# A change to a kernel

A Trainium2 kernel in Tile. Each change is traced through the code before it is run; then its result is given, and at the end why.

## The inputs

From the reference program:

~~~python
D_MODEL = 2048
BATCH = 1
SEQ = 256
DEPTH = 1
RWKV_WIDTH = D_MODEL // 2
RWKV_HEAD_DIM = 64
RWKV_HEADS = RWKV_WIDTH // RWKV_HEAD_DIM
DECAY_LORA = max(32, int(round(1.8 * RWKV_WIDTH ** 0.5 / 32)) * 32)
AAA_LORA = max(32, int(round(1.8 * RWKV_WIDTH ** 0.5 / 32)) * 32)
GATE_LORA = max(32, int(round(0.6 * RWKV_WIDTH ** 0.8 / 32)) * 32)
RWKV_COLS = 3 * RWKV_WIDTH + DECAY_LORA + AAA_LORA + GATE_LORA
RWKV_SPLITS = (RWKV_WIDTH, 2 * RWKV_WIDTH, 3 * RWKV_WIDTH,
               3 * RWKV_WIDTH + DECAY_LORA, 3 * RWKV_WIDTH + DECAY_LORA + AAA_LORA)
GN_EPS = 64e-5
L2_EPS = 1e-12
POOL_WIDTH = D_MODEL // 2
POOL_WINDOWS = (2, 4, 8, 16)
POOL_GROUPS = len(POOL_WINDOWS)
POOL_GROUP_DIM = POOL_WIDTH // POOL_GROUPS
IN_COLS = RWKV_COLS + POOL_WIDTH + 2 * D_MODEL
IN_SPLITS = (RWKV_COLS, RWKV_COLS + POOL_WIDTH, RWKV_COLS + POOL_WIDTH + D_MODEL)
D_FF = int(math.ceil(8 * D_MODEL / 3 / 256)) * 256
MACARON_WEIGHT = 0.5
NORM_EPS = 1e-6
def setup_inputs(seed: int = 0) -> dict:
    key = jax.random.key(seed)
    ks = iter(jax.random.split(key, 40))
    L, D, W = DEPTH, D_MODEL, RWKV_WIDTH
    def nrm(shape, scale):
        return jax.random.normal(next(ks), shape, jnp.float32) * scale
    def gain(shape):
        return 1.0 + nrm(shape, 0.1)
    return {
        'x': nrm((BATCH, SEQ, D), 1.0),
        'ln_ffn1_pre': gain((L, D)),
        'ln_ffn1_post': gain((L, D)),
        'ffn1_gate': nrm((L, D, D_FF), D ** -0.5),
        'ffn1_up': nrm((L, D, D_FF), D ** -0.5),
        'ffn1_down': nrm((L, D_FF, D), D_FF ** -0.5),
        'ln_mix_pre': gain((L, D)),
        'ln_mix_post': gain((L, D)),
        'w_in': nrm((L, D, IN_COLS), D ** -0.5),
        'rwkv_mu': jax.random.uniform(next(ks), (L, RWKV_COLS), jnp.float32),
        'rwkv_w0': jax.random.uniform(next(ks), (L, W), jnp.float32, -6.0, -0.5),
        'rwkv_w2': nrm((L, DECAY_LORA, W), 0.1),
        'rwkv_a0': nrm((L, W), 0.3),
        'rwkv_a2': nrm((L, AAA_LORA, W), 0.1),
        'rwkv_g2': nrm((L, GATE_LORA, W), GATE_LORA ** -0.5),
        'rwkv_k_k': 0.85 + nrm((L, W), 0.1),
        'rwkv_k_a': gain((L, W)),
        'rwkv_r_k': nrm((L, RWKV_HEADS, RWKV_HEAD_DIM), 0.1),
        'rwkv_gn_w': gain((L, W)),
        'rwkv_gn_b': nrm((L, W), 0.01),
        'w_proj_a': nrm((L, W, D), W ** -0.5),
        'pool_w': nrm((L, POOL_GROUPS, POOL_GROUP_DIM, POOL_GROUP_DIM), POOL_GROUP_DIM ** -0.5),
        'pool_scale': gain((L, POOL_WIDTH)),
        'w_proj_b': nrm((L, POOL_WIDTH, D), POOL_WIDTH ** -0.5),
        'w_out': nrm((L, D, D), D ** -0.5),
        'ln_ffn2_pre': gain((L, D)),
        'ln_ffn2_post': gain((L, D)),
        'ffn2_gate': nrm((L, D, D_FF), D ** -0.5),
        'ffn2_up': nrm((L, D, D_FF), D ** -0.5),
        'ffn2_down': nrm((L, D_FF, D), D_FF ** -0.5),
    }
def setup_inputs(seed=0):
    import zlib
    import numpy as np
    out = dict(_drawn_inputs(seed))
    spreads = {}
    factors = {'rwkv_w2': 3.902, 'rwkv_gn_b': 8.0}
    for name, (base, spread) in spreads.items():
        noise = np.random.default_rng([zlib.crc32(name.encode()), seed]).standard_normal(out[name].shape)
        drawn = base * np.exp(spread * noise) if base else spread * noise
        out[name] = jnp.asarray(drawn.astype(out[name].dtype))
    for name, factor in factors.items():
        out[name] = (out[name] * factor).astype(out[name].dtype)
    return out
~~~

## The kernel

This version passes the check below. Parts that the changes do not touch are left out, as marked.

~~~python
# ... lines 1 to 3 stand in the diff
import concourse.tile as tile
from concourse import mybir
from concourse.masks import make_identity
F32 = mybir.dt.float32
F32R = mybir.dt.float32r
AF = mybir.ActivationFunctionType
ALU = mybir.AluOpType
AX = mybir.AxisListType
PSUM = bass.MemoryType.PSUM
P = 128
D = 2048
S = 256
DFF = 5632
NKD = D // P
NKF = DFF // P
W = 1024
NKW = W // P
HD = 64
C = 64
NCH = S // C
RCOLS = 3360
POOL_WINDOWS = (2, 4, 8, 16)
NORM_EPS = 1e-6
GN_EPS = 64e-5
DECAY_C = math.exp(-0.5)
# ... lines 29 to 35 stand in the diff
ROWS = [("ln_mix_pre", 16), ("ln_ffn2_pre", 16), ("mu", 26), ("w0", 8), ("a0", 8),
        ("k_k", 8), ("k_a", 8)]
ROWS2 = [("r_k", 8), ("gn_w", 8), ("gn_b", 8), ("pool_scale", 8)]
class Block:
    def __init__(s, tc, ctx):
        s.tc = tc
# ... lines 42 to 48 stand in the diff
        s.tp = E(tc.tile_pool(name="tp", bufs=TB))
        s.sp = E(tc.tile_pool(name="sp", bufs=4))
        s.dp = E(tc.tile_pool(name="dp", bufs=1, space=bass.MemoryType.DRAM))
        s.pm = E(tc.tile_pool(name="pm", bufs=4, space=PSUM))
        s.pt = E(tc.tile_pool(name="pt", bufs=4, space=PSUM))
        s.ident = s.const([P, P], "ident")
# ... lines 55 to 57 left out
    def nm(s, p):
        s.n += 1
        return f"{p}_{s.n}"
    def const(s, shape, name, dt=F32):
        return s.cp.tile(list(shape), dt, tag=name, name=name)
    def unit(s, shape=(P, 1024), dt=F32, p="u"):
        return s.up.tile(list(shape), dt, tag="u", name=s.nm(p))
    def tmp(s, p="t"):
        return s.tp.tile([P, 512], F32, tag="t", name=s.nm(p))
    def rtmp(s, p="r"):
        return s.tp.tile([P, 256], F32, tag="r", name=s.nm(p), bufs=4)
    def small(s, w, tag, bufs=4):
        return s.sp.tile([P, w], F32, tag=tag, name=s.nm(tag), bufs=bufs)
    def psum(s, p="pt"):
        return s.pt.tile([P, 512], F32, tag="pt", name=s.nm(p))
    def load_w(s, w, k0, nk, c0, cw, split=False):
        nc = s.nc
        out = []
        step = 1 if split else max(1, 1024 // cw)
        for j in range(k0, k0 + nk, step):
            n = min(step, k0 + nk - j)
            w32 = s.wp.tile([P, 1024], F32, tag="w32", name=s.nm("w32"), bufs=W32_BUFS)
            wH = s.wp.tile([P, 1024], F32R, tag="wH", name=s.nm("wH"), bufs=WS_BUFS)
            wL = s.wp.tile([P, 1024], F32R, tag="wL", name=s.nm("wL"), bufs=WS_BUFS)
            v, vH, vL = [t[:, :n * cw].rearrange("p (k c) -> p k c", k=n)
                         for t in (w32, wH, wL)]
            nc.sync.dma_start(out=v, in_=w[j * P:(j + n) * P, c0:c0 + cw]
                              .rearrange("(k p) c -> p k c", p=P))
            with s.tc.high_priority(offset=BOOST):
                nc.scalar.copy(vH, v)
                nc.vector.tensor_tensor(out=vL, in0=v, in1=vH.bitcast(F32), op=ALU.subtract)
            for i in range(n):
                out.append((j + i, vH[:, i], vL[:, i]))
        return out
    def mm3(s, ps, aH, aL, bH, bL, start, stop):
        nc = s.nc
        nc.tensor.matmul(ps, aH, bH, start=start, stop=False)
        nc.tensor.matmul(ps, aH, bL, start=False, stop=False)
        nc.tensor.matmul(ps, aL, bH, start=False, stop=stop)
    def gemm_tok(s, w, c0, at, KT, evac, lead=False, trail=False, first=False):
        pss = [s.pm.tile([P, 512], F32, tag="mm", name=s.nm("mm")) for _ in range(2)]
        def do(k, wH, wL, h):
            xH, xL = at(k)
            s.mm3(pss[h], xH[:, h * P:h * P + P], xL[:, h * P:h * P + P], wH, wL,
                  k == 0, k == KT - 1)
        k0 = 0
        while k0 < KT:
            nk = 4
            if lead and k0 == 0 or trail and k0 + STAG == KT:
                nk = STAG
            elif trail and KT - STAG - k0 < 4:
                nk = max(KT - STAG - k0, 2)
            nk = min(nk, KT - k0)
            stag = (lead and k0 == 0) or (trail and k0 + nk == KT)
            ws = []
            for k1 in range(k0, k0 + nk, 4):
                ws += s.load_w(w, k1, min(4, k0 + nk - k1), c0, 512, first and k1 == 0)
                if not stag:
                    for k, wH, wL in ws:
                        do(k, wH, wL, 0)
                        do(k, wH, wL, 1)
                    ws = []
            if stag:
                for h in range(2):
                    for k, wH, wL in ws:
                        do(k, wH, wL, h)
                    if k0 + nk == KT:
                        evac(h, pss[h])
            k0 += nk
        if not trail:
# ... lines 128 to 134 stand in the diff
            for i, c0 in enumerate(cols):
                for k, wH, wL in s.load_w(w, k0, k1 - k0, c0, 512):
                    xH, xL = at(k)
# ... lines 138 to 163 stand in the diff
        nc.vector.tensor_reduce(out=t, in_=ss, axis=AX.X, op=ALU.add)
        t2 = s.small(1, "rt2")
        nc.vector.tensor_scalar(out=t2, in0=t, scalar1=1.0 / n, scalar2=NORM_EPS,
                                op0=ALU.mult, op1=ALU.add)
        r = s.small(1, "rs", bufs=8)
# ... lines 169 to 176 left out
    def transpose_split(s, src, T, j, h, gT=None):
        nc = s.nc
        ps = s.psum("tr").rearrange("p (k t) -> p k t", k=4)
# ... lines 180 to 198 left out
        src = T1.rearrange("p (h k j c) -> p h k j c", h=2, k=4, j=4)
# ... lines 200 to 212 left out
        at = s.T_at(uT)
# ... lines 214 to 283 left out
    def setup_mixer(s, prm):
        nc = s.nc
        s.col = {}
# ... lines 287 to 312 left out
        omu = s.const([P, 27], "omu")
        nc.vector.tensor_scalar(out=omu, in0=s.col["mu"], scalar1=-1.0, scalar2=1.0,
                                op0=ALU.mult, op1=ALU.add)
        s.col["omu"] = omu
        oka = s.const([P, 8], "oka")
        nc.vector.tensor_scalar(out=oka, in0=s.col["k_a"], scalar1=-1.0, scalar2=1.0,
                                op0=ALU.mult, op1=ALU.add)
        s.col["oka"] = oka
        m = s.mask = s.const([P, 2, C], "mask")
        nc.gpsimd.memset(m, 1.0)
        for h in range(2):
            for q, op in ((0, ALU.is_gt), (1, ALU.is_ge)):
# ... lines 325 to 351 stand in the diff
        at = s.T_at(uT)
        s.rsb = s.const([P, S], "rsb")
        sgb0 = s.unit((P, 2, 512), F32, "sgb0")
        def ev_sig(dst):
            def ev(h, ps):
                nc.scalar.activation(out=dst(h), in_=ps, func=AF.Sigmoid, scale=rs[h])
            return ev
        GA, GB = RCOLS + W, RCOLS + W + D
        s.gemm_tok(w_in, GB, at, NKD, ev_sig(lambda h: sgb0[:, h]), lead=True)
        for h in range(2):
# ... lines 362 to 365 left out
            nc.scalar.copy(s.rsb[:, h * P:h * P + P], ps[:, :P])
        s.R = [s.unit(p="R") for _ in range(15)]
        for t in s.R:
            nc.gpsimd.memset(t[:, :1], 0.0)
        lz = s.unit((P, 4, S), F32, "lz")
# ... lines 371 to 431 stand in the diff
        mbs = {}
        def ev_pa(c):
            def ev(h, ps):
                if h == 0:
                    mbs[c] = s.unit((P, 2, 512), F32, "mb")
                    nc.gpsimd.dma_start(out=mbs[c], in_=msp[c])
                sg = sga[c][:, h]
                nc.vector.tensor_tensor(out=sg, in0=ps, in1=sg, op=ALU.mult)
# ... lines 440 to 489 stand in the diff
        col = lambda nme, i: s.col[nme][:, hf * 4 + i:hf * 4 + i + 1]
        u4 = (P, 4, S)
        hs = slice(hf * 512, hf * 512 + 512)
        cs = lambda i: slice(i * P, (i + 1) * P)
        def reg(n, *shape):
            t = s.R[n]
            if len(shape) == 2:
                return t.rearrange("p (a b) -> p a b", a=shape[0])
            if len(shape) == 3:
                return t.rearrange("p (a b c) -> p a b c", a=shape[0], b=shape[1])
            if len(shape) == 4:
                return t.rearrange("p (a b c d) -> p a b c d", a=shape[0], b=shape[1],
                                   c=shape[2])
            return t
        ch = lambda t: t.rearrange("p i (c t) -> p i c t", c=NCH)
        fl = lambda t: t.rearrange("p i t -> p (i t)")
        gr = lambda t: t.rearrange("p i (c t) -> p (i c) t", c=NCH)
        lw2 = s.R[12]
# ... lines 508 to 513 stand in the diff
                T.matmul(ps[:, i], lw2[:64, cs(2 * q + i)], lz[:64, 0], start=True, stop=True)
            for i in range(2):
                A.activation(out=sw[:, 2 * q + i], in_=ps[:, i], func=AF.Sigmoid,
                             bias=col("w0", 2 * q + i))
        a = reg(2, 4, S)
        for q in range(2):
# ... lines 520 to 522 left out
            for i in range(2):
                A.activation(out=a[:, 2 * q + i], in_=ps[:, i], func=AF.Sigmoid,
                             bias=col("a0", 2 * q + i))
        pc = reg(4, 4, S)
        for i in range(4):
            V.tensor_tensor_scan(out=pc[:, i], data0=s.smask, data1=sw[:, i], initial=0.0,
                                 op0=ALU.mult, op1=ALU.add)
        lam = reg(0, 4, S)
# ... lines 531 to 542 stand in the diff
                T.matmul(ps[:, h * 8 + 2 * i:h * 8 + 2 * i + 2], sq[:, i, h * P:h * P + P],
                         s.bones[:, 0:P:64], start=True, stop=True)
        n1 = s.small(16, "n1", bufs=2)
        V.tensor_scalar(out=n1, in0=ps[:, :16], scalar1=1e-24, scalar2=None, op0=ALU.max)
        n2 = s.small(16, "n2", bufs=2)
        G.tensor_tensor(out=n2, in0=n1, in1=s.mhalf, op=ALU.pow)
# ... lines 549 to 554 stand in the diff
                for h in range(2):
                    o = h * 512 + (2 * q + i) * P
                    T.transpose(ps[:, i, h * P:h * P + P], nbf[:, o:o + P], s.ident)
            V.tensor_tensor(out=kk[:, 2 * q:2 * q + 2], in0=kk[:, 2 * q:2 * q + 2], in1=ps,
# ... lines 559 to 566 stand in the diff
            V.scalar_tensor_tensor(out=qb[:, i], in0=r[:, i], scalar=col("r_k", i),
                                   in1=k2[:, i], op0=ALU.mult, op1=ALU.mult)
        lc = s.small(16, "lc", bufs=2)
# ... lines 570 to 604 stand in the diff
                g8 = lambda t, sl: t[R, :, :, sl].rearrange("p i c t -> p (i c) t")
                V.tensor_tensor(out=g8(BK[q], h), in0=gr(a[R, i2]), in1=gr(ilam[R, i2]),
                                op=ALU.mult)
                V.tensor_tensor(out=g8(BK[q], 1 - h), in0=gr(k2[R, i2]), in1=gr(ilam[R, i2]),
                                op=ALU.mult)
                aa = g8(AR[q][h], 0)
                V.scalar_tensor_tensor(out=aa[:, :, 1:], in0=gr(kk[R, i2])[:, :, 1:],
                                       scalar=-1.0, in1=gr(lam[R, i2])[:, :, :C - 1],
                                       op0=ALU.mult, op1=ALU.mult)
                V.tensor_scalar(out=aa[:, :, :1], in0=gr(kk[R, i2])[:, :, :1], scalar1=-1.0,
# ... lines 615 to 625 stand in the diff
                    for h, R in ((0, E), (1, O)):
                        T.matmul(pAs[h][:, c], bk[R, i, c], ar[h][R, i, c], start=True,
# ... lines 628 to 638 stand in the diff
                for c in range(NCH):
                    for h, R in ((0, E), (1, O)):
                        T.transpose(pBs[h][:, i, c],
                                    bk[R, i, c].rearrange("p j t -> p (j t)"),
# ... lines 643 to 687 stand in the diff
                R = slice(h * 64 + 32, h * 64 + 64)
                T.matmul(ps[h * 64:h * 64 + 32, g], m1[R, g], tt[R, g, 32:64],
# ... lines 690 to 698 stand in the diff
                    T.matmul(pu[R, i], AR[i // 2][h][:, i % 2, c, 0], ev[:, i, c],
                             start=True, stop=True)
            eo = ((c + 1) % 2) * 512
            ea_ = s.R[0][:, eo:eo + 512].rearrange("p (h i t) -> p h i t", h=2, i=4)
            G.tensor_copy(ea_[O, 0], EVs[O, :, c])
# ... lines 704 to 715 stand in the diff
                    for R, h in ((E, 0), (O, 1)):
                        T.matmul(pS[R, i], BKt[i // 2][:, i % 2, c, h], ea_[:, h, i],
                                 start=True, stop=True)
                st = s.rtmp("st").rearrange("p (i t) -> p i t", i=4)
# ... lines 720 to 742 left out
            V.tensor_reduce(out=s2, in_=ysq, axis=AX.X, op=ALU.add)
            V.tensor_scalar(out=s2, in0=s2, scalar1=1.0 / HD, scalar2=GN_EPS,
                            op0=ALU.mult, op1=ALU.add)
            s3 = s.small(4, "g3")
# ... lines 747 to 755 stand in the diff
                T.matmul(pg[:, i], g2[:, 0, cs(2 * q + i)], lz[:, 1], start=i == 0,
                         stop=False, skip_group_check=True)
# ... lines 758 to 763 stand in the diff
                    for R in (E, O):
                        T.matmul(pt[R, i, c * C:(c + 1) * C], yn[R, 2 * q + i, c],
                                 s.ident[R, R], start=True, stop=True)
            for i in range(2):
# ... lines 768 to 775 left out
def kernel_body(tc, x, ln_ffn1_pre, ln_ffn1_post, ffn1_gate, ffn1_up, ffn1_down,
# ... lines 777 to 781 left out
    prm = dict(w_in=w_in[0], mu=rwkv_mu[0], w0=rwkv_w0[0], w2=rwkv_w2[0], a0=rwkv_a0[0],
# ... lines 783 to 785 left out
               w_proj_a=w_proj_a[0], w_proj_b=w_proj_b[0], w_out=w_out[0],
# ... lines 787 to 798 left out
        ps = s.psum("pg1")
# ... lines 800 to 840 left out
def kernel(**inputs):
# ... lines 842 to 848 left out
    for name in _INS:
        a = _np.ascontiguousarray(inputs[name])
        arrays[f"in_{name}_dram"] = a
        args.append(nc.dram_tensor(f"in_{name}_dram", a.shape, _mybir.dt.from_np(a.dtype),
                                   kind="ExternalInput").ap())
    for i, (shape, dtype) in enumerate(_OUTS):
        dt = _mybir.dt.from_np(_np.dtype(dtype))
        args.append(nc.dram_tensor(f"out_{i}_dram", shape, dt, kind="ExternalOutput").ap())
# ... lines 857 to 861 left out
~~~

## The check

Each version is built for the chip and then run in the instruction-level simulator with its race detector on. The run must end, and the outputs must be finite and agree with the reference within bounds. A version can fail by a data race, a semaphore race, a deadlock, NaN or inf, wrong values, a read of memory that it has not written, or a refusal by the build. The simulator fills memory that was never written with NaN and refuses most reads of bytes that still belong to an earlier tile. Tile gives a tile its slot at its first write; tiles of one tag take their slots in the order in which the code first writes them, while other ready work may be reordered; a deadlock over slots is found when the kernel is built. The race detector takes semaphore waits and drains, with what follows from them, as order. Queue order serves between TensorE's matmuls and transposes, except in the row-tile case below; on another engine it does not order a compute instruction's write after an earlier compute instruction's read, whatever the distance. It also counts as data races, when nothing orders them, two engines on one PSUM bank and 32-partition quadrant, reads included; two matmuls from different row tiles of one tiling mode into one bank and quadrant; and two Pool instructions in which different Q7 cores both read or both write the same 16 partitions, the cores being counted from each operand's start partition. A wait on an engine's compute instruction covers its earlier compute instructions. Most reads of SBUF or PSUM bytes last written under another tensor's name are refused, padding included.

## Change 1, to the kernel above

~~~diff
--- before.py
+++ after.py
@@ -1,3 +1,4 @@
+import itertools
 import math
 from contextlib import ExitStack
 import concourse.bass as bass
@@ -29,7 +30,7 @@
 W32_BUFS = 4
 WS_BUFS = 5
 BOOST = 2000
-ORDER = "a0 p a1 b0 b1 b2 b3"
+MM, MC = 0.2265, 0.12
 NUNITS = 33
 STAG = 10
 TB = 4
@@ -42,7 +43,6 @@
         s.nc = nc = tc.nc
         E = ctx.enter_context
         s.n = 0
-        s.after = []
         s.cp = E(tc.tile_pool(name="cp", bufs=1))
         s.wp = E(tc.tile_pool(name="wp", bufs=3))
         s.up = E(tc.tile_pool(name="up", bufs=NUNITS))
@@ -128,7 +128,19 @@
             with s.tc.high_priority(offset=BOOST):
                 for h in range(2):
                     evac(h, pss[h])
-    def gemm_pair(s, w, cols, at, KT, kh, evacs):
+    def tok_g(s, w, c0, at, KT, evac):
+        pss = [s.pm.tile([P, 512], F32, tag="mm", name=s.nm("mm")) for _ in range(2)]
+        for k0 in range(0, KT, 4):
+            for k, wH, wL in s.load_w(w, k0, min(4, KT - k0), c0, 512):
+                xH, xL = at(k)
+                for h in range(2):
+                    s.mm3(pss[h], xH[:, h * P:h * P + P], xL[:, h * P:h * P + P], wH, wL,
+                          k == 0, k == KT - 1)
+                    yield 3 * MM
+        with s.tc.high_priority(offset=BOOST):
+            for h in range(2):
+                evac(h, pss[h])
+    def pair_g(s, w, cols, at, KT, kh, evacs):
         pss = [[s.pm.tile([P, 512], F32, tag="mm", name=s.nm("mm")) for _ in range(2)]
                for _ in cols]
         for k0, k1 in ((0, kh), (kh, KT)):
@@ -138,26 +150,29 @@
                     for h in range(2):
                         s.mm3(pss[i][h], xH[:, h * P:h * P + P], xL[:, h * P:h * P + P],
                               wH, wL, k == 0, k == KT - 1)
+                        yield 3 * MM
+            yield None
         for i in range(len(cols)):
             for h in range(2):
                 evacs[i](h, pss[i][h])
-    def gemm_ch(s, w, c0, cw, at, KT, evac, kstep):
+    def ch_g(s, w, c0, cw, at, KT, evac, kstep):
         blocks = [(b, min(P, cw - b)) for b in range(0, cw, P)]
-        pss = [s.pm.tile([P, 512], F32, tag="mm", name=s.nm("mc")) for _ in blocks]
+        banks = [s.pm.tile([P, 512], F32, tag="mm", name=s.nm("mc"))
+                 for _ in range(0, len(blocks), 2)]
         for k0 in range(0, KT, kstep):
             for k, wH, wL in s.load_w(w, k0, min(kstep, KT - k0), c0, cw):
                 xH, xL = at(k)
-                for (b, m), ps in zip(blocks, pss):
-                    o = ps[:m, :S]
+                for i, (b, m) in enumerate(blocks):
+                    o = banks[i // 2][:m, i % 2 * S:i % 2 * S + S]
                     h_, l_ = wH[:, b:b + m], wL[:, b:b + m]
-                    s.nc.tensor.matmul(o, h_, xH, start=k == 0, stop=False)
-                    s.nc.tensor.matmul(o, l_, xH, start=False, stop=False)
-                    s.nc.tensor.matmul(o, h_, xL, start=False, stop=k == KT - 1)
+                    one = k == 0 and i % 2 == 0
+                    for n, (lh, rh) in enumerate(((h_, xH), (l_, xH), (h_, xL))):
+                        s.nc.tensor.matmul(o, lh, rh, start=one and n == 0,
+                                           stop=k == KT - 1 and n == 2,
+                                           skip_group_check=True)
+                    yield 3 * MC
         with s.tc.high_priority(offset=BOOST):
-            for i, (b, m) in enumerate(blocks):
-                evac(i, pss[i][:m, :S])
-        while s.after:
-            s.after.pop()()
+            evac([bk.rearrange("p (i t) -> p i t", i=2) for bk in banks])
     def rstd(s, ss, n):
         nc = s.nc
         t = s.small(1, "rt")
@@ -325,27 +340,31 @@
                 a = m[h * 64:h * 64 + 64, q]
                 nc.gpsimd.affine_select(out=a, in_=a, compare_op=op, fill=0.0, base=0,
                                         pattern=[[1, C]], channel_multiplier=-1)
+        s.dup = s.const([P, 2], "dup")
+        nc.vector.tensor_reduce(out=s.dup, in_=s.ident.rearrange("p (b d g) -> p d b g", b=4, d=2),
+                                axis=AX.XY, op=ALU.add)
         s.bones = s.const([P, P], "bones")
         nc.gpsimd.memset(s.bones, 0.0)
         for h in range(2):
             nc.gpsimd.memset(s.bones[h * 64:h * 64 + 64, h * 64:h * 64 + 64], 1.0)
-        s.zi = 0
-        s.zb = [s.const([P, S + 16], f"zb{i}") for i in range(2)]
-        for z in s.zb:
-            nc.gpsimd.memset(z[:, :16], 0.0)
+        s.zb = s.const([P, 2, S + 16], "zb")
+        nc.gpsimd.memset(s.zb[:, :, :16], 0.0)
         s.rcp = s.const([P, 16], "rcp")
         for t in range(16):
             nc.gpsimd.memset(s.rcp[:, t:t + 1], 1.0 / (t + 1))
-    def shift(s, ps, m, mc, out):
-        nc = s.nc
-        z = s.tmp("z")[:m, :S]
-        nc.vector.tensor_tensor(out=z, in0=ps, in1=s.rsb[:m], op=ALU.mult)
-        zm = s.zb[s.zi % 2][:, 15:]
-        s.zi += 1
-        nc.scalar.activation(out=zm[:m, 1:], in_=z, func=AF.Copy,
-                             scale=s.col["mu"][:m, mc:mc + 1])
-        nc.vector.scalar_tensor_tensor(out=out, in0=z, scalar=s.col["omu"][:m, mc:mc + 1],
-                                       in1=zm[:m, :S], op0=ALU.mult, op1=ALU.add)
+    def shift(s, ps, m, mc, outs):
+        nc = s.nc
+        n = len(outs)
+        z = s.tmp("z").rearrange("p (i t) -> p i t", i=2)[:m, :n]
+        nc.vector.tensor_tensor(out=z, in0=ps, in1=s.rsb[:m].unsqueeze(1)
+                                .to_broadcast([m, n, S]), op=ALU.mult)
+        for i, out in enumerate(outs):
+            zm = s.zb[:m, i, 15:]
+            nc.scalar.activation(out=zm[:, 1:], in_=z[:, i], func=AF.Copy,
+                                 scale=s.col["mu"][:m, mc + i:mc + i + 1])
+            nc.vector.scalar_tensor_tensor(out=out, in0=z[:, i],
+                                           scalar=s.col["omu"][:m, mc + i:mc + i + 1],
+                                           in1=zm[:, :S], op0=ALU.mult, op1=ALU.add)
     def mixer(s, prm, uT, rs, resid, emit, gpost, reload):
         nc = s.nc
         w_in = prm["w_in"]
@@ -371,61 +390,53 @@
         s.smask = lz[:, 3]
         nc.gpsimd.memset(s.smask, 1.0)
         nc.gpsimd.memset(lz[:, 3, 0:S:C], 0.0)
-        def ev_l(i, ps):
-            m = ps.shape[0]
-            s.shift(ps, m, 24 + i, lz[:m, i])
-            if i == 0:
-                nc.scalar.activation(out=lz[:64, 0], in_=lz[:64, 0], func=AF.Tanh)
-            else:
-                nc.scalar.activation(out=lz[:m, i], in_=lz[:m, i], func=AF.Sigmoid)
-        s.gemm_ch(w_in, 3 * W, 288, at, NKD, ev_l, 4)
+        def ev_l(banks):
+            s.shift(banks[0], P, 24, [lz[:, 0], lz[:, 1]])
+            s.shift(banks[1][:32, :1], 32, 26, [lz[:32, 2]])
+            nc.scalar.activation(out=lz[:64, 0], in_=lz[:64, 0], func=AF.Tanh)
+            nc.scalar.activation(out=lz[:, 1], in_=lz[:, 1], func=AF.Sigmoid)
+            nc.scalar.activation(out=lz[:32, 2], in_=lz[:32, 2], func=AF.Sigmoid)
         yT = [[s.unit((P, 4, S), F32R, n_) for n_ in ("yH", "yL")] for _ in range(2)]
-        def branch_a(hf):
-            z = {}
+        z = [{}, {}]
+        def z_g(hf):
             for nme, zc in (("k", 1), ("v", 2), ("r", 0)):
-                z[nme] = s.unit((P, 4, S), F32, "z" + nme)
+                z[hf][nme] = s.unit((P, 4, S), F32, "z" + nme)
                 for b in range(2):
                     c0 = zc * W + hf * 512 + b * 256
-                    def ev_z(i, ps):
-                        s.shift(ps, P, c0 // P + i, z[nme][:, b * 2 + i])
-                    s.gemm_ch(w_in, c0, 256, at, NKD, ev_z, 8)
-            for t in yT[hf]:
-                nc.scalar.copy(t[:, 0, :1], s.ident[:, :1])
-            s.rwkv(hf, z["r"], z["k"], z["v"], lz, prm, *yT[hf])
+                    def ev_z(banks):
+                        s.shift(banks[0], P, c0 // P,
+                                [z[hf][nme][:, b * 2 + i] for i in range(2)])
+                    yield from s.ch_g(w_in, c0, 256, at, NKD, ev_z, 8)
+        def chain(hf):
+            yield from s.rwkv(hf, z[hf]["r"], z[hf]["k"], z[hf]["v"], lz, prm, *yT[hf])
         pT = []
         def at_b(k):
             return pT[k // 2][0][:, k % 2], pT[k // 2][1][:, k % 2]
         msp = s.dp.tile([4, P, 2, 512], F32, tag="msp", name="msp")
-        def branch_b(c):
+        def b_g(c):
             if c == 0:
                 sg = [sgb0[:, 0], sgb0[:, 1]]
             else:
                 sg = [s.tmp("sgb"), s.tmp("sgb")]
-                s.gemm_tok(w_in, GB + c * 512, at, NKD, ev_sig(lambda h: sg[h]))
+                yield from s.tok_g(w_in, GB + c * 512, at, NKD, ev_sig(lambda h: sg[h]))
             def ev_pb(h, ps):
                 nc.vector.tensor_tensor(out=sg[h], in0=ps, in1=sg[h], op=ALU.mult)
                 nc.gpsimd.dma_start(out=msp[c, :, h], in_=sg[h])
-            while s.after:
-                s.after.pop()()
-            s.gemm_tok(prm["w_proj_b"], c * 512, at_b, NKW, ev_pb)
-        for step in ORDER.split():
-            if step == "p":
-                mix = None
-                for g, win in enumerate(POOL_WINDOWS):
-                    nxt = s.pool_window(g, win, at, w_in)
-                    if g:
-                        pT.append(s.pool_mix(g - 1, mix, prm["pool_w"]))
-                    mix = nxt
-                s.after.append(lambda: pT.append(s.pool_mix(3, mix, prm["pool_w"])))
-            elif step[0] == "a":
-                branch_a(int(step[1]))
-            else:
-                branch_b(int(step[1]))
+            yield from s.tok_g(prm["w_proj_b"], c * 512, at_b, NKW, ev_pb)
+        def p_g():
+            mix = None
+            for g, win in enumerate(POOL_WINDOWS):
+                mxT = s.unit((P, 2, 2, S), F32R, "mxT")
+                yield from s.pool_window(g, win, at, w_in, mxT)
+                if g:
+                    yield from s.pool_mix(g - 1, mix, prm["pool_w"], pT)
+                mix = mxT
+            yield from s.pool_mix(3, mix, prm["pool_w"], pT)
         sga = []
-        for c in range(4):
+        def ga_g(c):
             sg = s.unit((P, 2, 512), F32, "sga")
             sga.append(sg)
-            s.gemm_tok(w_in, GA + c * 512, at, NKD, ev_sig(lambda h: sg[:, h]))
+            yield from s.tok_g(w_in, GA + c * 512, at, NKD, ev_sig(lambda h: sg[:, h]))
         def at_a(k):
             return yT[k // 4][0][:, k % 4], yT[k // 4][1][:, k % 4]
         mT = s.new_T(4)
@@ -440,50 +451,87 @@
                 nc.vector.tensor_tensor(out=sg, in0=sg, in1=mbs[c][:, h], op=ALU.add)
                 s.transpose_split(sg, mT, c, h)
             return ev
-        s.gemm_pair(prm["w_proj_a"], (0, 512), at_a, NKW, 4, (ev_pa(0), ev_pa(1)))
+        pair = s.pair_g(prm["w_proj_a"], (0, 512), at_a, NKW, 4, (ev_pa(0), ev_pa(1)))
+        def rest():
+            yield from p_g()
+            yield from b_g(0)
+            yield from b_g(1)
+            yield from z_g(1)
+        def rest1():
+            yield from b_g(2)
+            yield from b_g(3)
+            for c in range(4):
+                yield from ga_g(c)
+            for t in pair:
+                if t is None:
+                    return
+                yield t
+        def weave(steps, fill):
+            for need in steps:
+                while need > 0:
+                    t = next(fill, None)
+                    if t is None:
+                        break
+                    need -= t
+        with s.tc.manual_schedule(engines={mybir.EngineType.PE}):
+            for _ in s.ch_g(w_in, 3 * W, 288, at, NKD, ev_l, 4):
+                pass
+            for _ in z_g(0):
+                pass
+            for hf, fill in enumerate((rest(), rest1())):
+                weave(chain(hf), fill)
+                left = sum(fill)
+        for _ in pair:
+            pass
         for c in range(2, 4):
             s.gemm_tok(prm["w_proj_a"], c * 512, at_a, NKW, ev_pa(c))
         s.post(prm["w_out"], s.T_at(mT), NKD, gpost, 1.0, resid, emit, reload)
-    def pool_window(s, g, win, at, w_in):
-        nc = s.nc
-        mxT = s.unit((P, 2, 2, S), F32R, "mxT")
-        def ev_b(i, ps):
-            zp = s.zb[i]
-            nc.vector.tensor_tensor(out=zp[:, 16:], in0=ps, in1=s.rsb, op=ALU.mult)
-            cur = zp
-            st = 1
-            while st < win:
-                nx = s.tmp("pl")[:, :S + 16]
-                lo = 16 - (win - 2 * st)
-                nc.vector.tensor_tensor(out=nx[:, lo:], in0=cur[:, lo:],
-                                        in1=cur[:, lo - st:S + 16 - st], op=ALU.add)
-                cur = nx
-                st *= 2
-            n = win - 1
-            fx = s.small(16, "fx", bufs=2)[:, :n]
-            nc.vector.tensor_tensor(out=fx, in0=cur[:, 16:16 + n], in1=s.rcp[:, :n],
+    def pool_window(s, g, win, at, w_in, mxT):
+        nc = s.nc
+        def ev_b(banks):
+            nc.vector.tensor_tensor(out=s.zb[:, :, 16:], in0=banks[0],
+                                    in1=s.rsb.unsqueeze(1).to_broadcast([P, 2, S]),
                                     op=ALU.mult)
-            nc.vector.tensor_tensor(out=fx, in0=fx, in1=zp[:, 16:16 + n], op=ALU.subtract)
-            mx = cur[:, 16:]
-            nc.vector.scalar_tensor_tensor(out=mx, in0=mx, scalar=1.0 / win,
-                                           in1=zp[:, 16:], op0=ALU.mult, op1=ALU.subtract)
-            nc.vector.tensor_copy(mx[:, :n], fx)
-            nc.scalar.copy(mxT[:, 0, i], mx)
-            nc.vector.tensor_tensor(out=mxT[:, 1, i], in0=mx, in1=mxT[:, 0, i].bitcast(F32),
-                                    op=ALU.subtract)
-        s.gemm_ch(w_in, RCOLS + g * 256, 256, at, NKD, ev_b, 8)
-        return mxT
-    def pool_mix(s, g, mxT, pool_w):
+            for i in range(2):
+                zp = s.zb[:, i]
+                cur = zp
+                st = 1
+                while st < win:
+                    nx = s.tmp("pl")[:, :S + 16]
+                    lo = 16 - (win - 2 * st)
+                    nc.vector.tensor_tensor(out=nx[:, lo:], in0=cur[:, lo:],
+                                            in1=cur[:, lo - st:S + 16 - st], op=ALU.add)
+                    cur = nx
+                    st *= 2
+                n = win - 1
+                fx = s.small(16, "fx", bufs=2)[:, :n]
+                nc.vector.tensor_tensor(out=fx, in0=cur[:, 16:16 + n], in1=s.rcp[:, :n],
+                                        op=ALU.mult)
+                nc.vector.tensor_tensor(out=fx, in0=fx, in1=zp[:, 16:16 + n],
+                                        op=ALU.subtract)
+                mx = cur[:, 16:]
+                nc.vector.scalar_tensor_tensor(out=mx, in0=mx, scalar=1.0 / win,
+                                               in1=zp[:, 16:], op0=ALU.mult,
+                                               op1=ALU.subtract)
+                nc.vector.tensor_copy(mx[:, :n], fx)
+                nc.scalar.copy(mxT[:, 0, i], mx)
+                nc.vector.tensor_tensor(out=mxT[:, 1, i], in0=mx,
+                                        in1=mxT[:, 0, i].bitcast(F32), op=ALU.subtract)
+        yield from s.ch_g(w_in, RCOLS + g * 256, 256, at, NKD, ev_b, 8)
+    def pool_mix(s, g, mxT, pool_w, pT):
         nc = s.nc
         yb = s.unit((P, 2, 2, S), F32R, "yb")
-        def ev(i, ps):
-            sc = s.col["pool_scale"][:, 2 * g + i:2 * g + i + 1]
-            nc.scalar.activation(out=yb[:, 0, i], in_=ps, func=AF.Copy, scale=sc)
-            nc.vector.scalar_tensor_tensor(out=yb[:, 1, i], in0=ps, scalar=sc,
-                                           in1=yb[:, 0, i].bitcast(F32),
-                                           op0=ALU.mult, op1=ALU.subtract)
-        s.gemm_ch(pool_w[g], 0, 256, lambda k: (mxT[:, 0, k], mxT[:, 1, k]), 2, ev, 2)
-        return yb[:, 0], yb[:, 1]
+        def ev(banks):
+            for i in range(2):
+                ps = banks[0][:, i]
+                sc = s.col["pool_scale"][:, 2 * g + i:2 * g + i + 1]
+                nc.scalar.activation(out=yb[:, 0, i], in_=ps, func=AF.Copy, scale=sc)
+                nc.vector.scalar_tensor_tensor(out=yb[:, 1, i], in0=ps, scalar=sc,
+                                               in1=yb[:, 0, i].bitcast(F32),
+                                               op0=ALU.mult, op1=ALU.subtract)
+        yield from s.ch_g(pool_w[g], 0, 256, lambda k: (mxT[:, 0, k], mxT[:, 1, k]), 2, ev,
+                          2)
+        pT.append((yb[:, 0], yb[:, 1]))
     def rwkv(s, hf, r, k, v, lz, prm, yH, yL):
         nc = s.nc
         V, A, G, T = nc.vector, nc.scalar, nc.gpsimd, nc.tensor
@@ -508,6 +556,7 @@
         G.dma_start(out=lw2[:64, :512], in_=prm["w2"][:, hs])
         G.dma_start(out=lw2[64:, :512], in_=prm["a2"][:, hs])
         sw = reg(0, 4, S)
+        yield 4
         for q in range(2):
             ps = s.psum("pw").rearrange("p (i t) -> p i t", i=2)
             for i in range(2):
@@ -531,12 +580,38 @@
         ilam = reg(1, 4, S)
         A.activation(out=fl(lam), in_=fl(pc), func=AF.Exp, scale=-DECAY_C)
         A.activation(out=fl(ilam), in_=fl(pc), func=AF.Exp, scale=DECAY_C)
+        E, O = slice(0, 64), slice(64, 128)
+        t5 = (2, NCH, 2, C)
+        BK = [reg(7, *t5), reg(8, *t5)]
+        AR = [[reg(9, *t5), reg(10, *t5)], [reg(11, *t5), reg(12, *t5)]]
+        EVs, ODs = reg(13, 4, NCH, C), reg(14, 4, NCH, C)
+        Xrb = reg(5, 16, C)
+        Xd = s.R[4][:, :512].rearrange("p (t g) -> p t g", g=16)
+        Xo = s.R[4][:, 512:].rearrange("p (g t) -> p g t", g=16)
+        BKt = [reg(1, *t5), reg(2, *t5)]
+        vs = reg(10, 4, S)
+        vp = lambda t: t.rearrange("p i (a b t) -> p (i a) b t", a=2, b=2)
+        for b in range(2):
+            A.copy(vp(vs)[:, :, b], vp(v)[:, :, 1 - b])
+        for pr in range(2):
+            yield 3
+            pss = []
+            for src in (v, vs):
+                ps = s.psum("pV").rearrange("p (i c) -> p i c", i=4)
+                for i in range(4):
+                    T.transpose(ps[:, i], src[:, i, pr * P:pr * P + P], s.ident)
+                pss.append(ps)
+            for b in range(2):
+                c = 2 * pr + b
+                pe, po = pss[1 - b], pss[b]
+                A.copy(EVs[O, :, c], pe[O, :, :64])
+                A.copy(ODs[E, :, c], po[E, :, 64:])
         kk = reg(3, 4, S)
         sq = reg(4, 4, S)
         for i in range(4):
-            V.tensor_scalar(out=kk[:, i], in0=k[:, i], scalar1=col("k_k", i), scalar2=None,
-                            op0=ALU.mult)
+            A.activation(out=kk[:, i], in_=k[:, i], func=AF.Copy, scale=col("k_k", i))
         A.activation(out=fl(sq), in_=fl(kk), func=AF.Square)
+        yield 3
         ps = s.psum("pn")
         for i in range(4):
             for h in range(2):
@@ -549,6 +624,7 @@
         nb = reg(4, 16, 64)
         V.tensor_copy(nb, n2.unsqueeze(2).to_broadcast([P, 16, 64]))
         nbf = nb.rearrange("p a b -> p (a b)")
+        yield 9
         for q in range(2):
             ps = s.psum("pk").rearrange("p (i t) -> p i t", i=2)
             for i in range(2):
@@ -559,8 +635,8 @@
                             op=ALU.mult)
         k2 = reg(5, 4, S)
         for i in range(4):
-            V.tensor_scalar(out=k2[:, i], in0=a[:, i], scalar1=col("k_a", i),
-                            scalar2=col("oka", i), op0=ALU.mult, op1=ALU.add)
+            A.activation(out=k2[:, i], in_=a[:, i], func=AF.Identity, scale=col("k_a", i),
+                         bias=col("oka", i))
         V.tensor_tensor(out=fl(k2), in0=fl(k2), in1=fl(k), op=ALU.mult)
         qb = reg(6, 4, S)
         for i in range(4):
@@ -570,35 +646,6 @@
         V.tensor_copy(lc, gr(lam)[:, :, C - 1])
         lc4 = lc.rearrange("p (i c) -> p i c", i=4)
         V.tensor_tensor(out=fl(a), in0=fl(kk), in1=fl(a), op=ALU.mult)
-        E, O = slice(0, 64), slice(64, 128)
-        t5 = (2, NCH, 2, C)
-        BK = [reg(7, *t5), reg(8, *t5)]
-        AR = [[reg(9, *t5), reg(10, *t5)], [reg(11, *t5), reg(12, *t5)]]
-        EVs, ODs = reg(13, 4, NCH, C), reg(14, 4, NCH, C)
-        Xab, Xrb = reg(4, 16, C), reg(5, 16, C)
-        BKt = [reg(1, *t5), reg(2, *t5)]
-        for q in range(2):
-            pb = s.psum("pb").rearrange("p (i t) -> p i t", i=2)
-            for i in range(2):
-                T.matmul(pb[:, i], s.bones, qb[:, 2 * q + i], start=True, stop=True)
-            V.tensor_tensor(out=qb[:, 2 * q:2 * q + 2], in0=pb, in1=v[:, 2 * q:2 * q + 2],
-                            op=ALU.mult)
-        vs = reg(10, 4, S)
-        vp = lambda t: t.rearrange("p i (a b t) -> p (i a) b t", a=2, b=2)
-        for b in range(2):
-            V.tensor_copy(vp(vs)[:, :, b], vp(v)[:, :, 1 - b])
-        for pr in range(2):
-            pss = []
-            for src in (v, vs):
-                ps = s.psum("pV").rearrange("p (i c) -> p i c", i=4)
-                for i in range(4):
-                    T.transpose(ps[:, i], src[:, i, pr * P:pr * P + P], s.ident)
-                pss.append(ps)
-            for b in range(2):
-                c = 2 * pr + b
-                pe, po = pss[1 - b], pss[b]
-                A.copy(EVs[O, :, c], pe[O, :, :64])
-                V.tensor_copy(ODs[E, :, c], po[E, :, 64:])
         for q in range(2):
             i2 = slice(2 * q, 2 * q + 2)
             for h, R in ((0, E), (1, O)):
@@ -615,11 +662,14 @@
                                 scalar2=None, op0=ALU.mult)
                 V.tensor_tensor(out=g8(AR[q][h], 1), in0=gr(r[R, i2]), in1=gr(lam[R, i2]),
                                 op=ALU.mult)
+        for t in (yH, yL):
+            A.copy(t[:, 0, :1], s.ident[:, :1])
         mb = s.mask.unsqueeze(1)
         for q in range(2):
             ar, bk = AR[q], BK[q]
             for i in range(2):
                 g4 = slice(8 * q + 4 * i, 8 * q + 4 * i + 4)
+                yield ((20, 0), (3, 4))[q][i]
                 pAs = [s.psum("pA").rearrange("p (c j t) -> p c j t", c=NCH, j=2)
                        for _ in range(2)]
                 for c in range(NCH):
@@ -628,11 +678,16 @@
                                  stop=True)
                 for h, R, RK in ((0, E, O), (1, O, E)):
                     ps = pAs[h]
-                    A.copy(Xab[R, g4], ps[R, :, 0])
+                    for o in (0, 32):
+                        A.copy(Xd[h * 64 + o:h * 64 + o + 32, :, g4]
+                               .rearrange("p t g -> p g t"),
+                               ps[h * 64 + o:h * 64 + o + 32, :, 0, o:o + 32])
+                    A.copy(Xo[h * 64:h * 64 + 32, g4], ps[h * 64:h * 64 + 32, :, 0, 32:])
                     V.tensor_tensor(out=Xrb[R, g4], in0=ps[R, :, 1],
                                     in1=mb[R, :, 1].to_broadcast([64, NCH, C]), op=ALU.mult)
                     V.tensor_tensor(out=ar[h][RK, i], in0=ps[RK],
                                     in1=mb[RK].to_broadcast([64, NCH, 2, C]), op=ALU.mult)
+            yield (6, 4)[q]
             pBs = [s.psum("pB").rearrange("p (i c t) -> p i c t", i=2, c=NCH)
                    for _ in range(2)]
             for i in range(2):
@@ -643,45 +698,50 @@
                                     s.ident[R, R])
             for h in range(2):
                 A.copy(BKt[q][:, :, :, h], pBs[h])
+        yield 2
+        for q in range(2):
+            pb = s.psum("pb").rearrange("p (i t) -> p i t", i=2)
+            for i in range(2):
+                T.matmul(pb[:, i], s.bones, qb[:, 2 * q + i], start=True, stop=True)
+            V.tensor_tensor(out=qb[:, 2 * q:2 * q + 2], in0=pb, in1=v[:, 2 * q:2 * q + 2],
+                            op=ALU.mult)
         G.memset(EVs[E, :, 0], 0.0)
         G.memset(ODs[O, :, 0], 0.0)
-        wt, tw = reg(3, 32, 32), reg(0, 32, 32)
-        for b in range(4):
-            R = slice(b * 32, b * 32 + 32)
-            o = (b % 2) * 32
-            V.transpose(out=wt[R], in_=Xab[R, :, o:o + 32].rearrange("p g t -> p t g")
-                        .unsqueeze(2).to_broadcast([32, 32, 2, 16]))
+        wt = reg(3, 32, 32)
+        tw = s.R[0][:, :512].rearrange("p (s t) -> p s t", s=16)
+        V.transpose(out=wt, in_=Xd.unsqueeze(2).to_broadcast([P, 32, 2, 16]))
         G.memset(tw, 0.0)
-        G.memset(s.R[0][:, 0:1024:33], 1.0)
+        for d in range(2):
+            A.copy(s.R[0][:, d:512:34], s.dup[:, d:d + 1].to_broadcast([P, 16]))
         for kq in range(31):
-            n, m = kq + 1, 31 - kq
+            n, m = kq // 2 + 1, 31 - kq
             pr = s.rtmp("pr")[:, :n * m].rearrange("p (a b) -> p a b", a=n)
             V.tensor_tensor(out=pr, in0=wt[:, kq + 1:, kq].unsqueeze(1).to_broadcast([P, n, m]),
                             in1=tw[:, :n, kq:kq + 1].to_broadcast([P, n, m]), op=ALU.mult)
             V.tensor_tensor(out=tw[:, :n, kq + 1:], in0=tw[:, :n, kq + 1:], in1=pr,
                             op=ALU.add)
-        tt, td, t11 = reg(7, 16, C), reg(8, 32, 32), reg(3, 32, 32)
-        m1 = s.R[0][:, :512].rearrange("p (g t) -> p g t", g=16)
+        tt = reg(7, 16, C)
+        t11 = s.R[3][:, :512].rearrange("p (s g) -> p s g", g=16)
+        td = s.R[3][:, 512:].rearrange("p (g t) -> p g t", g=16)
+        m1 = s.R[0][:, 512:].rearrange("p (g t) -> p g t", g=16)
         V.transpose(out=t11, in_=tw)
-        V.transpose(out=td, in_=tw.rearrange("p s t -> p t s"))
-        for b in range(4):
+        V.transpose(out=td, in_=t11.rearrange("p s g -> p g s"))
+        for b in (1, 3, 0, 2):
             R = slice(b * 32, b * 32 + 32)
             o = (b % 2) * 32
-            src = td[R, :, :16].rearrange("p t g -> p g t")
-            if b < 2:
-                A.copy(tt[R, :, o:o + 32], src)
-            else:
-                V.tensor_copy(tt[R, :, o:o + 32], src)
+            A.copy(tt[R, :, o:o + 32], td[R])
         for h in range(2):
             G.memset(tt[h * 64 + 32:h * 64 + 64, :, :32], 0.0)
+        yield 50
         ps = s.psum("pM").rearrange("p (g t) -> p g t", g=16)
         for g in range(16):
             for h in range(2):
                 T.matmul(ps[h * 64 + 32:h * 64 + 64, g],
-                         Xab[h * 64:h * 64 + 32, g, 32:64],
+                         Xo[h * 64:h * 64 + 32, g],
                          t11[h * 64:h * 64 + 32, :, g], start=True, stop=True)
         A.copy(m1[32:64], ps[32:64])
         V.tensor_copy(m1[96:128], ps[96:128])
+        yield 3.5
         ps = s.psum("pX").rearrange("p (g t) -> p g t", g=16)
         for g in range(16):
             for h in range(2):
@@ -690,9 +750,13 @@
                          start=True, stop=True)
         A.copy(tt[0:32, :, 32:64], ps[0:32])
         V.tensor_copy(tt[64:96, :, 32:64], ps[64:96])
+        g2 = reg(8, 2, 512)
+        G.dma_start(out=g2[:, 0], in_=prm["g2"][:P, hs])
+        G.dma_start(out=g2[:32, 1], in_=prm["g2"][P:, hs])
         yn = reg(3, 4, NCH, C)
         v4 = lambda ps: ps[:, :256].rearrange("p (i t) -> p i t", i=4)
         for c in range(NCH):
+            yield 1.8 if c else 2.8
             pu = v4(s.psum("pU"))
             for i in range(4):
                 for R, h, ev in ((E, 0, EVs), (O, 1, ODs)):
@@ -704,12 +768,14 @@
             G.tensor_copy(ea_[E, 1], ODs[E, :, c])
             us = s.rtmp("us").rearrange("p (i t) -> p i t", i=4)
             A.copy(us, pu)
+            yield 1.6
             pa = v4(s.psum("pSa"))
             for i in range(4):
                 for R in (E, O):
                     T.matmul(pa[R, i], tt[R, i * NCH + c], us[R, i], start=True, stop=True)
             V.tensor_copy(ea_[E, 0], pa[E])
             A.copy(ea_[O, 1], pa[O])
+            yield 1.7
             if c < NCH - 1:
                 pS = v4(s.psum("pS"))
                 for i in range(4):
@@ -747,9 +813,8 @@
             G.tensor_tensor(out=s3, in0=s2, in1=s.mhalf[:, :4], op=ALU.pow)
             V.tensor_tensor(out=yc, in0=yc, in1=s3.unsqueeze(2).to_broadcast([P, 4, C]),
                             op=ALU.mult)
-        g2 = reg(8, 2, 512)
-        G.dma_start(out=g2[:, 0], in_=prm["g2"][:P, hs])
-        G.dma_start(out=g2[:32, 1], in_=prm["g2"][P:, hs])
+        yield 3
+        pgs = []
         for q in range(2):
             pg = s.psum("pg").rearrange("p (i t) -> p i t", i=2)
             for i in range(2):
@@ -758,6 +823,10 @@
             for i in range(2):
                 T.matmul(pg[:, i], g2[:32, 1, cs(2 * q + i)], lz[:32, 2], start=False,
                          stop=i == 1, skip_group_check=True)
+            pgs.append(pg)
+        yield 5
+        for q in range(2):
+            pg = pgs[q]
             pt = s.psum("pT").rearrange("p (i t) -> p i t", i=2)
             for i in range(2):
                 for c in range(NCH):
~~~

### Trace

1. Hunks in order.
   - Constants: `MM, MC` replace `ORDER`; `s.after` goes.
   - `tok_g`, `pair_g`, `ch_g` become generators on tag "mm" (4 banks); `ch_g` packs two 256-column blocks per bank.
   - `setup_mixer`: new `dup` [P,2]; one `zb` [P,2,272].
   - `shift` takes a list of outputs.
   - `mixer`: generators woven under `manual_schedule` for PE; unit tiles z, mxT, yb, sga, yT.
   - `pool_window` and `pool_mix` use the packed banks.
   - `rwkv`: yields; EVs/ODs/vs moved up; kk and k2 on ScalarE; Xab split into Xd and Xo in R[4]; the 32-wide solve halved to 16 rows through `dup`; td and t11 in R[3], m1 in R[0]'s upper half; pb moved down, g2 moved up; both pg before pt.

2. `ch_g` packing. Can block 1 lose or inherit sums? `one = k == 0 and i % 2 == 0`, and start holds only at n == 0. At k=0, block 0 clears the whole 2 KiB bank over its quadrants. Block 1's first matmul has start=False, finds its columns 256..511 clear and overwrites; the Trainium skill's PSUM page gives this as the first legal idiom for groups on disjoint columns. At k=1..15 both add. The lora call has blocks 128, 128, 32: two banks, the third block starting its own bank with m=32. Its evac reads `banks[1][:32, :1]`, exactly what was written. Closed.

3. `shift` indices. z is tmp [P,512] viewed as 2x256, cut to [m,n]. `zm = s.zb[:m, i, 15:]`; ScalarE writes zm[:,1:] (columns 16..271) and the shifted read takes 15..270. Column 15 comes from `memset(s.zb[:, :, :16], 0.0)` and is never overwritten, since pool writes `[:, :, 16:]`. mu columns: 24, 25, 26 for lora, `c0 // P + i` for z, as before. Tile orders sharing of `zb` between pool and shift. No fault.

4. Generator closures. Could `ev_z` run after b or c0 has changed? `yield from` completes `ch_g`, evac included, before the loop advances. b_g's sg is local per call. `pair` stops at `yield None`; rest1 returns there, and the mixer still holds `pair`, so it is resumed by `for _ in pair`. That second half reads yT[1] after chain(1) is exhausted. `sum(fill)` meets only floats, because rest1 swallows the None. p_g precedes b_g(0), so pT has four entries when `at_b` indexes 0..3.

5. Unit slots, 33, with PE in program order. The definition of `new_T` is left out; 2048x256 in H and L makes 8 units if all are tag "u". Base: 8 + sgb0 + 15 R + lz = 25; z(0) gives 28. Does a fill evac need a slot freed only by later PE work?
   - A window is 16·2·0.36 = 11.5 µs, so mxT0 is written around chain need 11.5.
   - yH and yL are written just before the yield of 20, after all readers of k and r have been emitted, so k and r can release.
   - From there: 8+1+15+1+v+yT 2 = 28. At yb2: yb0, yb1, yb2, mxT2, mxT3 make 33. At yb3: four yb and mxT3 make 33.
   - z(1) comes at fill 51.8+10.9+32.6 = 95 µs; pb, which frees v, is emitted before the yield of 50 at cumulative 61. sgb0 is freed by b_g(0). 8+15+1+2+4+3 = 33.
   - yT(1): z(1) k and r are freed, v stays: 8+15+1+2+4+1+2 = 33. sga's 4 come after b_g(3) frees four yb.

   The old order with the same counting would need 34 in a1 (sgb0 alive, z 3, yb 4, yT 2), yet it passes, so the real count is smaller. There is no cycle on these numbers.

6. PSUM slots. tag mm: ch_g 1 (lora 2), tok_g 2, pair 4; the fills are sequential and each evac is emitted before the next group starts, and pair comes after the last ga evac. tag pt, 4: pV two, pA two, pB two, pg two plus pt one at a time. Each is evacuated by already emitted code. tag t, 4: sg holds two through proj_b, and at those fill positions (62..95 in chain 0, 0..65 in chain 1) no printed chain code calls `tmp`. Closed for the printed lines.

7. The moved chain buffers. vs is R[10], read by pV before AR[0][1] (also R[10]) is written. EVs R[13] and ODs R[14] have no other use until c=0. Xd and Xo occupy R[4], last read as nbf by the pk transposes, emitted earlier. Xrb R[5] follows k2's last read in BK. qb R[6] and v survive until pb. g2 in R[8] is loaded after BK[1]'s last use in pA/pB, and td is no longer there. All views belong to the same tile, so Tile tracks them and the name stays.

8. Xd contents. For o in (0,32), partitions h·64+o.. get columns o..o+31 of g4 = 8q+4i..+3; the four trips fill all 16 g over 128 partitions. Xo is written only on h·64..+31 and read only there by pM. `wt = transpose` of [32,2,16] gives wt[(d,g),t,j] = Xd[j,t,g], as before; the unmasked part is unused because the loop takes `wt[:, kq+1:, kq]`.

9. The halved solve. dup[p,d] sums ident columns b·32+d·16+g, hence 1 where (p//16)%2 == d. `d:512:34` for d=0 gives 0,34,...,510 and for d=1 gives 1,...,511: 16 entries each, matching [P,16]. Position 34s+d is row s, column 2s+d: identity row 2s+d on the half with parity d. Trip kq=0: n=1, m=31; the d=1 half has tw[0,0]=0, so adds zero. kq=15: n=8, m=16, 128 ≤ 256 of rtmp. kq=30: n=16, m=1. Rows 2s+d ≤ kq are all covered. tw is fully zeroed first.

10. Transposing back. Block s of tw: in[(d,g),t] goes to partition t, column s·32+d·16+g = (2s+d)·16+g, so t11[t,row,g] is right. td from "p g s": td[row,g,t], copied to tt[R,:,o:o+32]. Operand shapes [P,32,16] against [P,16,32] differ, but the old `wt[R]` against [32,32,2,16] differed in rank as well, with equal element counts here too. tt's four quadrant blocks: two from td, one memset, one from pX. m1 is written on 32..63 and 96..127 and read there; ea_ at c=0 reuses R[0][:,512:] after pX reads m1, an order Tile tracks.

11. New operands. Activation with Identity, per-partition scale and bias; Copy with a column scale is already used in shift. Copies of 32 partitions start at 0/32/64/96. pM and pX row tiles at 0 and 64 write different quadrants. The ACT and DVE reads of a pA bank are same-tile accesses, which Tile serialises.

12. Forecast. No step found a fault. The riskiest access is the unit-slot balance under fixed PE order, closed by `yield 2` and pb standing before `yield 50`, which frees v before z(1); next is the `d:512:34` diagonal, closed by the counts in step 9. Left-out lines keep some doubt. It is expected to pass.

Verdict before the run: it passes the check (chance of passing: 77 in 100).

### Result

The version passed the check. It also gave the right result on a Trainium2 chip.

## Why change 1 passed

A near version deadlocked:

~~~text
DeadlockException: Deadlock detected!
Tile yb_1481_8884 (needed by I-8947, InstActivation from kernel.py::528) is waiting for a slot of tag 'u' of pool 'up' (bufs=33); all of that tag's slots are held by R_1068_5865, R_1069_5866, R_1070_5867, R_1071_5868, R_1072_5869, R_1073_5870, R_1074_5871, R_1075_5872, R_1076_5873, R_1077_5874, R_1078_5875, R_1079_5876, R_1080_5877, R_1081_5878, R_1082_5879, lz_1083_5895, sgb0_1037_5706, xH_43_302, xH_45_304, xH_47_306, xH_49_308, xL_44_303, xL_46_305, xL_48_307, xL_50_309, yH_1084_5898, yL_1085_5899, yb_1395_8280, yb_1423_8488, yb_1475_8849, zk_1211_6889, zr_1289_7558, zv_1250_7213.
[cut]
~~~

From that version to this one (the hunks that bear on the fault; 16 others are left out):

~~~diff
--- before.py
+++ after.py
@@ -454,6 +455,10 @@
         def rest():
             yield from p_g()
-            for c in range(4):
-                yield from b_g(c)
+            yield from b_g(0)
+            yield from b_g(1)
+            yield from z_g(1)
+        def rest1():
+            yield from b_g(2)
+            yield from b_g(3)
             for c in range(4):
                 yield from ga_g(c)
@@ -474,12 +479,7 @@
             for _ in z_g(0):
                 pass
-            z1 = z_g(1)
-            r = rest()
-            weave(chain(0), itertools.chain(z1, r))
-            for _ in z1:
-                pass
-            weave(chain(1), r)
-            for _ in r:
-                pass
+            for hf, fill in enumerate((rest(), rest1())):
+                weave(chain(hf), fill)
+                left = sum(fill)
         for _ in pair:
             pass
~~~

The place most likely to break was the 33 slots of tag "u" once `manual_schedule` fixes the PE order. In the near version `itertools.chain(z1, r)` issued z(1) before the pool work. Its message lists the holders: 15 R, lz, sgb0, 8 xH/xL, one yH/yL pair, 3 yb, and one zk/zv/zr set (z(1), by its name numbers). 15+1+1+8+2+3+3 = 33. The fourth yb waits for a slot. The next releases lie behind it in PE order: sgb0 in `b_g(0)`, the yb readers in `w_proj_b`, z(1) in chain(1). That is a cycle.

The passing `rest()` puts `yield from z_g(1)` after `b_g(0)` and `b_g(1)`. At the fourth yb only zv of half 0 stands in for the three z tiles: 8+1+15+1+2+1+4 = 32. By z(1), sgb0 is freed by `b_g(0)`, and zv by pb, which is emitted at chain need 61, before fill 95: 8+15+1+2+4+3 = 33, an exact fit. `rest1()` holds `b_g(2)` and `b_g(3)`, which release the yb before the sga.

The rule, that a tile waits for a slot and later work in a fixed order cannot free it, comes from the code and the message.

The trace in hindsight. Step 5 decided it, with z(1) placed after `b_g(0)`.

False in step 5: "four yb and mxT3 make 33"; pool_mix(3)'s matmuls have read mxT3 before yb3 is written, so 32 (yb2 likewise 32 without mxT2). Also "would need 34 in a1": that omits a0's yT pair, so 36. "So the real count is smaller" does not follow: the old kernel had no `manual_schedule`, so the b steps could probably run early and free sgb0 and four yb (not run).

False in step 7: "no other use until c=0"; `G.memset(EVs[E, :, 0], 0.0)` and its ODs twin come earlier.

False in step 11: "pM and pX row tiles at 0 and 64" holds for pM only. pX takes its operands from `slice(h * 64 + 32, h * 64 + 64)`, so its row tiles are at 32 and 96. Its outputs start at partitions 0 and 64, so the quadrants still differ and the conclusion stands.

Step 5's 8 units for `new_T` were a guess from left-out lines; the message's xH/xL confirm it. Step 6 rested on left-out chain lines; the pass settles that.

To carry over. When a change fixes one engine's order over generators that share a slot pool, count the live tiles at each first write, and check that every release needed lies earlier in that fixed order.
